# A change to a kernel

A Trainium2 kernel in raw Bass. Each change is traced through the code before it is run; then its result is given, and at the end why.

## The inputs

From the reference program:

~~~python
D_MODEL = 1024
BATCH = 1
SEQ = 256
DEPTH = 1
MEM_LEN = 256
NORM_EPS = 1e-6
SSD_HEAD_DIM = 64
SSD_HEADS = D_MODEL // SSD_HEAD_DIM
SSD_INNER = SSD_HEADS * SSD_HEAD_DIM
SSD_GROUPS = 4
SSD_HEADS_PER_GROUP = SSD_HEADS // SSD_GROUPS
SSD_STATE = 128
SSD_CONV = 4
SSD_CHUNK = 128
SSD_CONV_CH = SSD_INNER + 2 * SSD_GROUPS * SSD_STATE
FOX_HEAD_DIM = 128
FOX_HEADS = D_MODEL // FOX_HEAD_DIM
FOX_INNER = FOX_HEADS * FOX_HEAD_DIM
Q_BLOCK = 128
N_BRANCH = 2
IN_SPLITS = (SSD_INNER, SSD_CONV_CH, SSD_HEADS, FOX_INNER, FOX_INNER, FOX_INNER, FOX_HEADS, N_BRANCH * D_MODEL)
IN_COLS = sum(IN_SPLITS)
X_HEADS = 4
X_HEAD_DIM = D_MODEL // X_HEADS
N_EXPERTS = 32
TOP_K = 4
D_EXPERT = D_MODEL
SWIGLU_ALPHA = 1.702
SWIGLU_LIMIT = 7.0
EXPERT_BLOCK = 128
kernel_name = 'hybrid_ssd_fox_moe_layer'
~~~

The reference program's inputs, by name, type and shape:

~~~text
x: float32 [1, 256, 1024]
mem: float32 [1, 256, 1024]
norm_mix_g: float32 [1, 1024]
w_in: float32 [1, 1024, 8216]
conv_w: float32 [1, 4, 2048]
conv_b: float32 [1, 2048]
dt_bias: float32 [1, 16]
a_log: float32 [1, 16]
d_skip: float32 [1, 16]
ssd_norm_g: float32 [1, 1024]
w_ssd_branch: float32 [1, 1024, 1024]
b_forget: float32 [1, 8]
w_fox_branch: float32 [1, 1024, 1024]
b_gates: float32 [1, 2, 1024]
w_out: float32 [1, 1024, 1024]
norm_cross_g: float32 [1, 1024]
norm_mem_g: float32 [1, 1024]
w_cross_q: float32 [1, 1024, 1024]
w_cross_kv: float32 [1, 1024, 2048]
w_cross_o: float32 [1, 1024, 1024]
norm_ffn_g: float32 [1, 1024]
w_router: float32 [1, 1024, 32]
b_router: float32 [1, 32]
w_expert_in: float32 [1, 32, 1024, 2048]
b_expert_in: float32 [1, 32, 2048]
w_expert_out: float32 [1, 32, 1024, 1024]
b_expert_out: float32 [1, 32, 1024]
norm_final_g: float32 [1024]
~~~

## The kernel

This version passes the check below. Parts that the changes do not touch are left out, as marked.

~~~python
from contextlib import ExitStack
import numpy as np
import concourse.bass as bass
from concourse import mybir
D = 1024
S = 256
P = 128
KT = D // P
TB = S // P
SSD_H, SSD_P = 16, 64
SSD_G = 4
FOX_H = 8
# ... lines 13 to 24 left out
LIMIT, ALPHA = 7.0, 1.702
# ... lines 26 to 33 left out
def layer_program(nc, x, mem, norm_mix_g, w_in, conv_w, conv_b, dt_bias, a_log, d_skip, ssd_norm_g,
# ... lines 35 to 42 left out
    def add(name, w, col0, *numbers):
# ... lines 44 to 60 left out
    NU = len(units)
    ON_ACT = {"xbc", "z", "q", "gate", "cq"}
    BY_TOKEN = {"v", "cv"}
    def unit(name, n):
        return next(u for u, (a, b, _) in enumerate(units) if (a, b) == (name, n))
    def drained(u):
        act = units[u][0] in ON_ACT
        return act, sum((units[v][0] in ON_ACT) == act for v in range(u + 1))
# ... lines 69 to 73 left out
    PJ = 3
    with ExitStack() as ctx:
# ... lines 76 to 82 left out
        def page(n, count=PAGE, at=0):
            return arena[:, n * PAGE + at:n * PAGE + at + count]
        def tiles(ap, n):
            return ap.rearrange("p (c t) -> p c t", c=n)
        def rounded(name, first, shape):
            return nc.alloc_sbuf_tensor_at(name, shape, f32r, offset=arena_at + 4 * PAGE * first)
        xin = tiles(page(0), TB)
        memin = tiles(page(1), TB)
        xb = tiles(page(2, 16 * 260), 16)
        cbm = tiles(page(4, 1536, 64), SSD_G)
        PT = page(4, 384, 64)
        xc = tiles(page(5, 2 * PAGE), 16)
        zs = tiles(page(8), KT)
        xdt = tiles(page(9), TB)
        qT, kT, V = tiles(page(0), KT), tiles(page(1), KT), tiles(page(7), TB)
        dm = [page(2, 384, 384 * j) for j in range(4)]
        ytmp = [page(3, 256, 256 * j) for j in range(2)]
        gate = tiles(page(2, 2 * PAGE), 16)
        merged = tiles(page(5), KT)
        mtmp = tiles(page(0), KT)
        ft = [page(4, 384, 448 + 384 * j) for j in range(2)]
        negc = page(4, 384, 1216)
        kxT, Vx, qx = tiles(page(6), KT), tiles(page(7), TB), tiles(page(20), KT)
# ... lines 106 to 112 left out
        for name, first in (("A", 16), ("B", 18), ("C", 8)):
            splits[name] = [rounded(f"{name}_{part}", first + j, [P, KT, S]) for j, part in enumerate(("hi", "lo"))]
        A_, B_, C_ = splits["A"], splits["B"], splits["C"]
        muT = tiles(page(20), KT)
        sq = tiles(page(21), KT)
        hT = tiles(page(22), KT)
        xtok = tiles(page(22), TB)
        uT = tiles(page(23), KT)
        def w_at(at, n):
            return page(12, n, at)
        xgs, xgT, glu = (w_at(512 * j, 512) for j in range(3))
        sgT, sg = w_at(1536, 256), w_at(1792, 256)
        sig, lin, actT, ys = (w_at(2048 + 512 * j, 512) for j in range(4))
        spare = page(13)
        outsb = tiles(page(1), TB)
# ... lines 128 to 132 left out
        head_sums = tiles(page(18, 2 * PAGE), SSD_H)
        fox_sums = tiles(page(23), FOX_H)
# ... lines 135 to 137 left out
        raw, sp, af = (tiles(late[:, at:at + 48], TB) for at in (1280, 1328, 1376))
        dt = tiles(late[:, 1424:1456], TB)
# ... lines 140 to 143 left out
        b1raw = tiles(page(1), 2)
# ... lines 145 to 152 left out
        tri = sb("tri", [P, 384])
        c_d = sb("c_d", [P, 1])
        c_s = sb("c_s", [P, P])
        eps = sb("eps", [P, 1])
        prm = sb("prm", [P, 144])
        brt = sb("brt", [P, NE])
        wrt = sb("wrt", [P, KT, NE])
        actok = sb("actok", [P, TB, 24])
        st = sb("st", [P, TB])
# ... lines 162 to 167 stand in the diff
        iotai = sb("iotai", [P, 2, NI], i32)
        islot = sb("islot", [P, 2, NI])
        ifurther = sb("ifurther", [NE, 2, NI])
        fulls = sb("fulls", [NE, MAX_EXTRA])
        rowi = sb("rowi", [P, 1], i32)
        rowf = sb("rowf", [P, 1])
        tab = sb("tab", [P, 25 * 64])
        table_at = iter(range(0, 25 * 64, 64))
# ... lines 176 to 181 stand in the diff
        chosen_at = table(4)
        lg_part = chosen_at
        chosen = chosen_at.rearrange("p (b k e) -> p b k e", b=TB, k=TOPK)
        posT = chosen_at[0:NE, :]
        pe2, pb2 = table(1, NE), table(1, NE)
        taken = by_block(chosen_at[:, 0:64])
        v8, i8f = (tiles(ap, TB) for ap in (lambda t: (t[:, 0:16], t[:, 16:32]))(table(1)))
# ... lines 189 to 200 left out
        ps = ctx.enter_context(nc.psum_tensor("ps", [P, 8, 512], f32))
# ... lines 202 to 206 left out
        w_done = sem("w_done")
        a_hi_ready, a_lo_ready = sem("a_hi_ready"), sem("a_lo_ready")
        act_drained, dve_drained = sem("act_drained"), sem("dve_drained")
        consts, dsk_ready = sem("consts"), sem("dsk_ready")
        pool_chain, dve_chain, act_chain = sem("pool_chain"), sem("dve_chain"), sem("act_chain")
        prm_psum, prm_ready = sem("prm_psum"), sem("prm_ready")
        tr_psum, tr_copied, tr_squared = sem("tr_psum"), sem("tr_copied"), sem("tr_squared")
        squared = sem("squared")
        sq_summed = sem("sq_summed")
        ms_psum, ms_root, st_ready, ms_rows, normed, normed_tiles = (sem("ms_psum"), sem("ms_root"), sem("st_ready"),
# ... lines 217 to 238 left out
        tok_psum, tok_ready = sem("tok_psum"), sem("tok_ready")
        wrt_ready, pos_psum, gt_ready = sem("wrt_ready"), sem("pos_psum"), sem("gt_ready")
        lg_psum, top_ready, ex_ready, msk_ready = (
            sem("lg_psum"), sem("top_ready"), sem("ex_ready"), sem("msk_ready"))
# ... lines 243 to 251 left out
        last_loaded = [[sem(f"last_loaded{b}_{k}") for k in range(4)] for b in range(2)]
# ... lines 253 to 255 left out
        h_psum, glu_ready, sig_ready, act_ready = (sem("h_psum"), sem("glu_ready"),
# ... lines 257 to 305 left out
        def _(sp_):
            for half in range(2):
                cols = slice(512 * half, 512 * (half + 1))
                sp_.dma_start(xin[:, :, cols], x[0][:, cols].rearrange("(b p) d -> p b d", p=P)).then_inc(ld_xs[half], 16)
# ... lines 310 to 343 left out
            sp_.wait_ge(w_done, 2 * unit("cq", 3) + 2)
# ... lines 345 to 352 left out
            sp_.wait_ge(w_done, 2 * unit("cv", 3) + 2)
# ... lines 354 to 360 left out
            sp_.wait_ge(w_lo_ready, 2 * (NU - 1))
            piece(6, 0)
            sp_.wait_ge(w_lo_ready, 2 * NU)
            piece(6, 1)
            sp_.wait_ge(w_done, 2 * (NU - 1))
            piece(5, 0)
            sp_.wait_ge(w_done, 2 * NU)
# ... lines 368 to 371 left out
            sp_.wait_ge(ms_psum, 2)
# ... lines 373 to 413 left out
            for tb in range(TB):
                for half in range(2):
                    cols = slice(512 * half, 512 * (half + 1))
                    sp_.wait_ge(out_ready, 4 if tb else half + 1)
# ... lines 418 to 420 left out
        def _(pool):
            done = [0]
            def link(ins):
                done[0] += 1
                ins.then_inc(pool_chain, 1)
                pool.wait_ge(pool_chain, done[0])
            nc.gpsimd.memset(ident[:, :], 0.0).then_inc(pool_chain, 1)
            nc.gpsimd.memset(tri[:, :], 1.0).then_inc(pool_chain, 1)
# ... lines 429 to 434 left out
            nc.gpsimd.memset(eps[:, :], EPS).then_inc(consts, 1)
            for at in (0, 256):
                nc.gpsimd.affine_select(out=tri[:, at:at + P], in_=tri[:, at:at + P], compare_op=ALU.is_ge,
                                        fill=0.0, base=0, pattern=[[1, P]], channel_multiplier=-1).then_inc(consts, 1)
                nc.gpsimd.affine_select(out=fmask[:, at:at + P], in_=fmask[:, at:at + P], compare_op=ALU.is_ge,
# ... lines 440 to 442 left out
            link(nc.gpsimd.iota(iotai[:, :, :], pattern=[[0, 2], [1, NI]], base=0, channel_multiplier=0))
            nc.gpsimd.tensor_copy(iota[:, :, :], iotai[:, :, :]).then_inc(consts, 1)
            link(nc.gpsimd.iota(rowi[:, :], pattern=[[0, 1]], base=0, channel_multiplier=1))
# ... lines 446 to 454 left out
            link(nc.gpsimd.memset(halves[:, :], 0.0))
            for h in range(2):
                rows = slice(64 * h, 64 * (h + 1))
                link(nc.gpsimd.memset(halves[rows, rows], 1.0))
            nc.gpsimd.tensor_scalar(islot[:, :, :], iota[:, :, :], -NO_SLOT, None, ALU.add).then_inc(pool_chain, 1)
            for b in range(2):
                nc.gpsimd.tensor_scalar(ifurther[:, b, :], iota[0:NE, 0, :], float(b - NE), None, ALU.add).then_inc(pool_chain, 1)
# ... lines 462 to 471 left out
            nc.gpsimd.tensor_tensor(wrt[:, :, :], wrt[:, :, :],
                                    prm[:, G_FFN:G_FFN + KT].unsqueeze(2).to_broadcast([P, KT, NE]),
                                    ALU.mult).then_inc(wrt_ready, 1)
            pool.wait_ge(cb_ready, SSD_G)
            def group_squares(g):
                pool.wait_ge(gsq, 2 * g + 2)
                nc.gpsimd.tensor_tensor(sq[:, 2 * g, :], sq[:, 2 * g, :], sq[:, 2 * g + 1, :], ALU.add).then_inc(gsq_summed, 1)
            for h in range(SSD_H):
                if h in (7, 11, 15):
                    group_squares((h - 7) // 4)
                pool.wait_ge(s_exp, h + 1)
                nc.gpsimd.tensor_tensor(dm[h % 4], dm[h % 4], cbm[:, h // 4, :], ALU.mult).then_inc(s_mt, 1)
            group_squares(3)
            for n in range(2):
# ... lines 486 to 492 stand in the diff
            idn = ident[:, :]
            def transposes(src, n):
                for j in range(4):
                    if n:
                        pe.wait_ge(tr_copied, 4 * (n - 1) + j + 1)
                    elif j % 2 == 0:
                        pe.wait_ge(ld_xs[j // 2], 16)
                    for c in (2 * j, 2 * j + 1):
                        for tb in range(TB):
                            at = (c % 2) * S + tb * P
                            last = nc.tensor.transpose(ps[:, 4 + j, at:at + P], src[:, tb, c * P:(c + 1) * P], idn)
                    last.then_inc(tr_psum, 1)
            def mean_squares(squares, count, summed=0):
                for c in range(KT):
                    if summed and 1 <= c <= 5:
                        continue
                    if summed and c == 0:
                        pe.wait_ge(sq_summed, summed)
                    elif c % 2 == 0:
                        pe.wait_ge(squares, count + c // 2 + 1)
                    for tb in range(TB):
                        last = mm(ps[:, 3, 508 + tb:509 + tb], sq[:, c, tb * P:(tb + 1) * P], c_d[:, 0:1],
                                  start=(c == 0 and tb == 0), stop=(c == KT - 1), skip_group_check=True)
                last.then_inc(ms_psum, 1)
            def inverse_rows(n):
                pe.wait_ge(st_ready, n + 1)
                for tb in range(TB):
                    last = mm(ps[:, 3, tb * P:(tb + 1) * P], st[:, tb:tb + 1].to_broadcast([P, P]), idn,
                              start=True, stop=True)
                last.then_inc(ms_rows, 1)
            def project(name, n, act, ready=None, between=None):
                u = unit(name, n)
                a_hi, a_lo = act
                if u >= PJ:
                    on_act, count = drained(u - PJ)
                    pe.wait_ge(act_drained if on_act else dve_drained, count)
                def tile_ready(k):
# ... lines 530 to 536 stand in the diff
                        for k in range(KT):
                            wh, wl = w_hi[:, slots, k, :], w_lo[:, slots, k, :]
                            mm(o, a_hi[:, k, rows], wh, start=(k == 0), stop=False)
                            mm(o, a_hi[:, k, rows], wl, start=False, stop=False)
                            last = mm(o, a_lo[:, k, rows], wh, start=False, stop=(k == KT - 1))
                    else:
# ... lines 543 to 550 left out
                        if j == 0:
                            last.then_inc(w_done, 1)
                            if between:
                                between()
                last.then_inc(w_done, 2 if name in BY_TOKEN else 1)
# ... lines 556 to 565 left out
            for _ in range(6):
                mm(ps[:, 7, 0:S], idn, tri[:, 0:S], start=True, stop=True)
# ... lines 568 to 596 left out
            for j in range(4):
                tb, half = j // 2, j % 2
                pe.wait_ge(xc_ready, 4 * (half + 1))
                for c in range(4):
                    last = nc.tensor.transpose(ps[:, 4 + j, c * P:(c + 1) * P],
                                               xc[:, 4 * half + c, tb * P:(tb + 1) * P], idn)
# ... lines 603 to 607 left out
            mm(ps[:, 3, 64:88], tri[:, 0:P], af[:, 0, :], start=True, stop=True)
            mm(ps[:, 3, 96:120], tri[:, P:2 * P], af[:, 0, :], start=True, stop=False)
            mm(ps[:, 3, 96:120], tri[:, 0:P], af[:, 1, :], start=False, stop=True)
            mm(ps[0:24, 3, 256:512], af[:, 0, :], tri[:, 0:S], start=True, stop=False)
            mm(ps[0:24, 3, 256 + P:512], af[:, 1, :], tri[:, 0:P], start=False, stop=True).then_inc(cum_psum, 1)
# ... lines 613 to 644 left out
            on_act, count = drained(unit("k", 3))
            pe.wait_ge(dve_drained, count)
            pe.wait_ge(act_drained, drained(unit("q", 3))[1])
# ... lines 648 to 650 left out
            for tb in range(TB):
                for g in range(SSD_G):
                    last = mm(ps[:, 5, 4 * tb + g:4 * tb + g + 1], sq[:, 2 * g, tb * P:(tb + 1) * P], c_g[:, 0:1],
# ... lines 654 to 659 left out
            for g in range(SSD_G):
                for tb in range(TB):
                    at = (g % 2) * S + tb * P
                    last = mm(ps[:, 3 + 2 * (g // 2), at:at + P], gst[:, tb, g:g + 1].to_broadcast([P, P]), idn,
                              start=True, stop=True)
            last.then_inc(g_rows, 1)
            for h in range(1, FOX_H + 1):
# ... lines 667 to 674 left out
                for j in range(3):
                    last = nc.tensor.transpose(ps[:, 3, j * P:(j + 1) * P], ft[y % 2][:, j * P:(j + 1) * P], idn)
# ... lines 677 to 694 left out
            project("ck", 1, B_, between=lambda: mean_squares(squared, 0, 1))
# ... lines 696 to 701 left out
            for h in range(X_H + 1):
                if h < X_H:
                    if h == 0:
                        pe.wait_ge(dve_drained, drained(unit("ck", 3))[1])
                    if h >= 2:
                        pe.wait_ge(x_exp, 2 * (h - 1))
                    pe.wait_ge(act_drained, drained(unit("cq", h))[1])
# ... lines 709 to 714 left out
                if h >= 1:
                    pe.wait_ge(x_norm, 2 * h)
                    for m in range(TB):
                        for b in range(TB):
                            at = m * S + b * P
                            last = nc.tensor.transpose(ps[:, 3, at:at + P],
                                                       xp[y % 2][:, b * S + m * P:b * S + (m + 1) * P], idn)
# ... lines 722 to 724 left out
                if h >= 1:
                    pe.wait_ge(dve_drained, drained(unit("cv", y))[1])
                    pe.wait_ge(xpt_copied, y + 1)
                    if y >= 2:
                        pe.wait_ge(ox_lo, y - 1)
                    for j in range(2):
                        for m in range(TB):
                            last = mm(ps[:, 4 + y % 2, j * S:(j + 1) * S],
# ... lines 733 to 740 stand in the diff
                return last
            def by_token(c):
                for tb in range(TB):
                    last = mm(ps[:, 4 + 2 * tb + c // 4, (c % 4) * P:(c % 4 + 1) * P],
                              hT[:, c, tb * P:(tb + 1) * P], idn, start=(c % 4 == 0), stop=False,
                              skip_group_check=True)
                    if c % 4 == 3:
                        last.then_inc(tok_psum, 1)
            def first_logits():
                pe.wait_ge(dve_drained, drained(unit("co", 1))[1])
                pe.wait_ge(wrt_ready, 1)
                for c in range(4):
                    last = mm(ps[32 * c:32 * (c + 1), 0, P:P + S], wrt[:, c, :], hT[:, c, :], start=True, stop=True)
                last.then_inc(parts_psum, 1)
            def third_logits():
                pe.wait_ge(parts_copied, 2)
                for tb in range(TB):
# ... lines 758 to 767 stand in the diff
                        last = mm(ps[:, 3, 508 + tb:509 + tb], sq[:, c, tb * P:(tb + 1) * P], c_d[:, 0:1],
                                  start=(c == 0 and tb == 0), stop=(c == KT - 1), skip_group_check=True)
                return last
            project("co", 0, A_, (ox_lo, 0, 2))
            project("co", 1, A_)
# ... lines 773 to 796 stand in the diff
                mm(ps[0:1, 3, 1:2], tri[0:NE, P:P + 1], ec[:, 1:2], start=True, stop=True).then_inc(off_psum, 1)
            def further_rows():
                pe.wait_ge(table_ready, 1)
                for n, table_ in enumerate((posm, gt)):
                    if n:
                        pe.wait_ge(gt_ready, 1)
                    for tb in range(TB):
                        last = nc.tensor.transpose(ps[0:NE, 3, S * n + tb * P:S * n + (tb + 1) * P], table_[:, tb, :], idn)
# ... lines 805 to 816 left out
            def gather(i1):
                pe.wait_ge(sel_ready, 2 * i1)
                for tb in range(TB):
                    for half in range(2):
                        last = mm(ps[64 * half:64 * (half + 1), 2, :], sel[:, 64 * tb:64 * (tb + 1)],
                                  xtok[:, tb, 512 * half:512 * (half + 1)], start=(tb == 0), stop=(tb == TB - 1))
                last.then_inc(xg_psum, 1)
            def gathered_transposes(i1):
                first = type(i1) is int and i1 == 1
                pe.wait_ge(xg_copied, i1 + (0 if first else 1))
                for m in range(4):
                    if first and m == 2:
# ... lines 829 to 835 stand in the diff
                    for half in range(2):
                        rows = slice(64 * half, 64 * (half + 1))
                        last = mm(ps[:, 4 + 2 * tb + half, :], sgT[rows, tb * P:(tb + 1) * P], ys[rows, :],
                                  start=False, stop=bool(each), skip_group_check=True)
                    if each:
                        last.then_inc(each, 1)
# ... lines 842 to 844 left out
            pe.wait_ge(tok_ready, 4)
# ... lines 846 to 852 left out
            def weights_in(i, parts):
                first = type(i) is int and i == 0
                pe.wait_ge(xgt_ready, i + (1 if first else 2))
                for s in range(2):
                    for h in range(2):
# ... lines 858 to 862 left out
                        for c in range(2):
# ... lines 864 to 869 left out
                            for b in range(2):
                                for half in range(2):
                                    columns = w_c[:, b * DE:(b + 1) * DE].rearrange("p (q a m) -> p q a m", a=2, m=4)
                                    last = mm(ps[64 * half:64 * (half + 1), b, :], xg_cols[:, 2 * h + c, s, :],
                                              columns[:, :, half, :], start=False, stop=(s + h + c == 3), skip_group_check=True)
# ... lines 875 to 889 left out
            def gates(i):
                pe.wait_ge(sg_ready, 2 * i + 2)
                if type(i) is int and i == TABLES_AT:
                    pe.wait_ge(item_ready, 1)
                for tb in range(TB):
                    last = nc.tensor.transpose(ps[:, 3, tb * P:(tb + 1) * P], sg[:, tb * P:(tb + 1) * P], idn)
                last.then_inc(sgt_psum, 1)
# ... lines 897 to 903 stand in the diff
                bias(1)
                pe.wait_ge(at_ready, i + 1)
                bias(0)
            def weights_out(i, parts):
                pe.wait_ge(at_ready, i + 1)
# ... lines 909 to 915 left out
            def out_pass(cols, bank, w, h, c):
                for half in range(2):
                    at = D * c + 512 * half
                    last = mm(ps[64 * half:64 * (half + 1), bank, :], cols[:, c, h, :], w[:, at:at + 512],
# ... lines 920 to 931 left out
            def last_two(i):
                def out_piece(b, cols, bank, k):
                    pe.wait_ge(last_loaded[b][k], 16)
                    for c in (2 * (k % 2), 2 * (k % 2) + 1):
                        last = out_pass(cols, bank, e_half(PIECES + b, k // 2), k // 2, c)
# ... lines 937 to 1005 left out
        def _(act):
            A = nc.scalar.activation
            done = [0]
            def link(ins):
                done[0] += 1
                ins.then_inc(act_chain, 1)
                act.wait_ge(act_chain, done[0])
            def squares(n, src):
                for tb in range(TB):
                    A(page(21, D, D * tb), src[:, tb, :], ACT.Square, accum_out=smal[:, tb, 2:3]).then_inc(tr_squared, 1)
            def root(n):
                act.wait_ge(*((tr_squared, 2), (tr_squared, 4), (ms_psum, 1), (ms_psum, 2))[n])
# ... lines 1018 to 1020 left out
                if n < 2:
                    A(st[:, :], smal[:, :, 2], ACT.Sqrt, scale=1.0 / D, bias=eps[:, :]).then_inc(ms_root, 1)
                else:
                    A(st[:, :], ps[:, 3, 508:508 + TB], ACT.Sqrt, bias=eps[:, :]).then_inc(ms_root, 1)
# ... lines 1025 to 1029 left out
            def split_tile(u, j):
                p = 2 * u + j
                act.wait_ge(w_loaded[u % 2], 16 * (u // 2 + 1))
                if p >= 4:
                    act.wait_ge(w_done, p - 3)
                A(w_hi[:, p % 4, :, :], raw_w[u % 2][:, :, j * P:(j + 1) * P], ACT.Copy).then_inc(w_hi_ready, 1)
# ... lines 1036 to 1038 left out
            def split_pair(name, src, dst, ready, count, step, j):
                act.wait_ge(ready, count + step * (j + 1))
                A(dst[0][:, 2 * j:2 * j + 2, :], src[:, 2 * j:2 * j + 2, :], ACT.Copy).then_inc(a_hi_ready, 1)
# ... lines 1042 to 1048 left out
            def drain(name, n):
# ... lines 1050 to 1052 left out
                act.wait_ge(w_done, 2 * u + 2)
                bank = ps[:, u % PJ, :]
# ... lines 1055 to 1069 left out
            for at, src in ((CW, conv_w[0].rearrange("k (c p) -> (k c) p", p=P)),
# ... lines 1071 to 1076 left out
                act.dma_start(prow[at:at + src.shape[0], :], src).then_inc(ld_prm, 16)
# ... lines 1078 to 1081 left out
            for half in range(2):
                act.wait_ge(ld_xs[half], 16)
# ... lines 1084 to 1088 left out
            for n in range(8):
# ... lines 1090 to 1097 left out
                for c in (2 * n, 2 * n + 1):
                    A(xc[:, c, :], xb[:, c, 1:1 + S], ACT.Copy, scale=prm[:, CW + c:CW + c + 1]).then_inc(conv_begun, 1)
# ... lines 1100 to 1104 left out
            A(df_part, ps[:, 5, 0:S], ACT.Copy).then_inc(parts_copied, 1)
# ... lines 1106 to 1123 left out
            for h in range(SSD_H + 3):
# ... lines 1125 to 1129 left out
                if h >= 3 and h % 2 == 1:
                    c = (h - 3) // 2
                    act.wait_ge(gated, c + 1)
                    A(sq[:, c, :], zs[:, c, :], ACT.Square).then_inc(gsq, 1)
            def exps(h):
                act.wait_ge(f_score, 4 * h + 4)
                t = ft[h % 2]
                A(t[:, 0:P], t[:, 0:P], ACT.Exp, bias=mx[:, h % 2, 0:1], accum_out=rsum[:, h % 2, 0:1]).then_inc(f_exp, 1)
                A(t[:, P:384], t[:, P:384], ACT.Exp, bias=mx[:, h % 2, 1:2], accum_out=rsum[:, h % 2, 1:2]).then_inc(f_exp, 1)
# ... lines 1139 to 1142 left out
            A(gst[:, :, :], ps[:, 5, 0:TB * SSD_G].rearrange("p (a b) -> p a b", a=TB), ACT.Sqrt, bias=eps[:, :]).then_inc(g_root, 1)
# ... lines 1144 to 1147 left out
            for h in range(1, FOX_H + 1):
                split_weights(unit(*FOX_FILL[h]) + 1)
# ... lines 1150 to 1157 left out
                A(PT, ps[:, 3, 0:384], ACT.Copy).then_inc(pt_copied, 1)
# ... lines 1159 to 1162 left out
                A(C_[0][:, y, :], ps[:, 5, 0:S], ACT.Copy).then_inc(yf_hi, 1)
                if h == 7:
                    act.wait_ge(act_drained, drained(unit("gate", 7))[1])
# ... lines 1166 to 1169 left out
            for n in range(4):
                step("fox", n)
                if n == 0:
                    act.wait_ge(w_done, 2 * unit("ssd", 3) + 2)
                    split_act("mu", muT, B_, normed, 2, 0)
                act.wait_ge(merge_made, n + 1)
                A(A_[0][:, 2 * n:2 * n + 2, :], merged[:, 2 * n:2 * n + 2, :], ACT.Copy).then_inc(a_hi_ready, 1)
            step("ck", 0)
            act.wait_ge(ld_b1, 64)
            for h in range(2):
                rows = slice(64 * h, 64 * (h + 1))
                A(b1p[rows, :, :].rearrange("p b (q m) -> p b q m", m=4),
                  b1raw[rows, :, :].rearrange("p b (q h m) -> p b q h m", h=2, m=4)[:, :, :, h, :], ACT.Copy).then_inc(b1_rounded, 1)
            def pair_square(name, n):
                act.wait_ge(dve_drained, drained(unit(name, n))[1])
                A(sq[:, 2 * n:2 * n + 2, :], hT[:, 2 * n:2 * n + 2, :], ACT.Square).then_inc(squared, 1)
            for n in range(4):
                step("out", n)
                if n:
                    pair_square("out", n - 1)
            pair_square("out", 3)
# ... lines 1191 to 1197 left out
            for h in range(X_H + 1):
                y = h - 1
                if h < X_H:
# ... lines 1201 to 1203 left out
                    for b in range(TB):
                        A(xp[h % 2][:, S * b:S * (b + 1)], ps[:, 6 + h % 2, S * b:S * (b + 1)], ACT.Exp,
                          bias=mx[:, h % 2, b:b + 1], accum_out=rsum[:, h % 2, b:b + 1]).then_inc(x_exp, 1)
                if h >= 1:
# ... lines 1208 to 1210 left out
                    A(xPT, ps[:, 3, :], ACT.Copy).then_inc(xpt_copied, 1)
                if h < X_H:
                    step("cv", h)
                if h >= 1:
                    act.wait_ge(xo_psum, y + 1)
                    A(A_[0][:, 2 * y:2 * y + 2, :].rearrange("p a b -> p (a b)"), ps[:, 4 + y % 2, :], ACT.Copy).then_inc(ox_hi, 1)
            step("co", 0)
            for n in range(4):
                if n < 3:
                    step("co", n + 1)
# ... lines 1221 to 1241 stand in the diff
            act.wait_ge(xg_psum, 1)
            for q in range(2):
                A(gathered_half(xgs, q), gathered_half(ps[:, 2, :], q), ACT.Copy).then_inc(xg_copied, 1)
            act.wait_ge(meta_ready, 1)
            n_items = act.value_load(meta[0:1, NI:NI + 1], min_val=NE, max_val=MAX_ITEMS)
            def sigmoid(i):
                act.wait_ge(glu_ready, i + 1)
                A(sig, glu, ACT.Sigmoid, scale=ALPHA).then_inc(sig_ready, 1)
            def gates(i):
                act.wait_ge(sgt_psum, i + 1)
                A(sgT, ps[:, 3, 0:S], ACT.Copy).then_inc(sgt_ready, 1)
            def acts(i, to=actT):
                act.wait_ge(at_psum, i + 1)
                A(to, ps[:, 0, :], ACT.Copy).then_inc(at_ready, 1)
            def result(i, bank=3):
                act.wait_ge(y_psum, i + 1)
                A(ys, ps[:, bank, :], ACT.Copy).then_inc(y_ready, 1)
# ... lines 1259 to 1267 left out
            A(posT[:, :], ps[0:NE, 3, 0:S], ACT.Copy).then_inc(ptr_ready, 1)
            A(gtT[:, :], ps[0:NE, 3, S:2 * S], ACT.Copy).then_inc(ptr_ready, 1)
            act.wait_ge(item_psum, 1)
            act.wait_ge(gt_ready, 1)
            A(ipos[:, :, further], ps[:, 3, 256:320].rearrange("p (a b) -> p a b", a=2), ACT.Copy)
            A(igate[:, :, further], ps[:, 3, 320:384].rearrange("p (a b) -> p a b", a=2), ACT.Copy)
            A(meta[0:1, 0:NI], ps[0:1, 3, 384:384 + NI], ACT.Copy).then_inc(item_ready, 1)
# ... lines 1275 to 1281 left out
            A(warm, eps[:, :], ACT.Sqrt)
# ... lines 1283 to 1286 left out
            with act.If(n_items > NE):
# ... lines 1288 to 1290 left out
                A(warm, eps[:, :], ACT.Sqrt)
            for tb in range(TB):
# ... lines 1293 to 1295 left out
                A(outsb[:, tb, :], ps[:, 4 + 2 * tb:6 + 2 * tb, :].rearrange("p a b -> p (a b)"), ACT.Square,
                  accum_out=smal[:, tb, 2:3]).then_inc(f_sq, 1)
                act.wait_ge(f_sq, tb + 1)
                A(smal[:, tb, 3:4], smal[:, tb, 2:3], ACT.Sqrt, scale=1.0 / D, bias=eps[:, :]).then_inc(f_root, 1)
            act.wait_ge(f_inverse, 2)
            A(outsb[:, 1, 0:512], xgs, ACT.Copy, scale=smal[:, 1, 1:2]).then_inc(out_ready, 1)
        @block.vector
        def _(dve):
            V_ = nc.vector
            done = [0]
            def link(ins):
                done[0] += 1
                ins.then_inc(dve_chain, 1)
                dve.wait_ge(dve_chain, done[0])
            def inverse(n):
                dve.wait_ge(ms_root, n + 1)
                V_.reciprocal(st[:, :], st[:, :]).then_inc(st_ready, 1)
# ... lines 1313 to 1317 left out
            def apply_norm(n, src, dst, gain, name=None, pair=None):
                dve.wait_ge(ms_rows, n + 1)
                for c in range(KT):
                    ins = V_.scalar_tensor_tensor(out=dst[:, c, :], in0=src[:, c, :],
# ... lines 1322 to 1355 left out
            def drain(name, n):
# ... lines 1357 to 1359 left out
                dve.wait_ge(w_done, 2 * u + 2)
                bank = ps[:, u % PJ, :]
# ... lines 1362 to 1371 left out
                elif name == "ssd":
                    ins = V_.tensor_tensor(merged[:, pair, :], two, gate[:, pair, :], ALU.mult)
                elif name == "fox":
                    link(V_.tensor_tensor(mtmp[:, pair, :], two, gate[:, 8 + 2 * n:10 + 2 * n, :], ALU.mult))
                    ins = V_.tensor_tensor(merged[:, pair, :], merged[:, pair, :], mtmp[:, pair, :], ALU.add)
                else:
                    ins = V_.tensor_tensor(hT[:, pair, :], hT[:, pair, :], two, ALU.add)
                ins.then_inc(dve_drained, 1)
                if name == "fox":
                    dve.wait_ge(dve_drained, drained(u)[1])
# ... lines 1382 to 1390 left out
            def conv(n):
                pair = (2 * n, 2 * n + 1)
                for tap in range(1, 4):
                    for c in pair:
                        if tap == 1:
                            dve.wait_ge(conv_begun, c + 1)
                        else:
                            dve.wait_ge(dve_chain, done[0] - 1 if tap == 2 or c == pair[0] else done[0])
                        ins = V_.scalar_tensor_tensor(out=xc[:, c, :], in0=xb[:, c, 1 + tap:1 + tap + S],
                                                      scalar=prm[:, CW + 16 * tap + c:CW + 16 * tap + c + 1],
                                                      in1=xc[:, c, :], op0=ALU.mult, op1=ALU.add)
                        if tap < 3:
                            ins.then_inc(dve_chain, 1)
# ... lines 1404 to 1431 left out
            for j in range(4):
                tb, half = j // 2, j % 2
                dve.wait_ge(xdt_psum, j + 1)
                V_.tensor_tensor(xdt[:, tb, 512 * half:512 * (half + 1)].rearrange("p (h e) -> p h e", e=64),
                                 ps[:, 4 + j, :].rearrange("p (h e) -> p h e", e=64),
                                 dt[:, tb, 8 * half:8 * half + 8].unsqueeze(2).to_broadcast([P, 8, 64]),
                                 ALU.mult).then_inc(xdt_ready, 1)
# ... lines 1439 to 1442 left out
            for g in range(SSD_G):
                dve.wait_ge(cb_psum, g + 1)
                V_.tensor_tensor(cbm[:, g, :], ps[:, 4 + g, 0:384], tri[:, :], ALU.mult).then_inc(cb_ready, 1)
# ... lines 1446 to 1448 left out
            for h in range(SSD_H + 3):
# ... lines 1450 to 1460 left out
                if h >= 3 and h % 2 == 1:
                    c = (h - 3) // 2
                    dve.wait_ge(sy_psum, 2 * c + 2)
                    V_.scalar_tensor_tensor(out=ytmp[c % 2], in0=xc[:, c, :], scalar=dsk[:, c:c + 1],
                                            in1=ps[:, 6 + c % 2, 0:S], op0=ALU.mult, op1=ALU.add).then_inc(y_read, 1)
                    dve.wait_ge(y_read, c + 1)
                    V_.tensor_tensor(zs[:, c, :], ytmp[c % 2], zs[:, c, :], ALU.mult).then_inc(gated, 1)
            def scores(h):
# ... lines 1469 to 1479 left out
                V_.scalar_tensor_tensor(out=t[:, 0:P], in0=sc[:, 0:P], scalar=actok[:, 0, r:r + 1], in1=negc[:, 0:P],
                                        op0=ALU.add, op1=ALU.add).then_inc(f_score, 1)
                V_.scalar_tensor_tensor(out=t[:, P:384], in0=sc[:, P:384], scalar=actok[:, 1, r:r + 1],
                                        in1=negc[:, P:384], op0=ALU.add, op1=ALU.add).then_inc(f_score, 1)
                dve.wait_ge(f_score, 4 * h + 2)
                V_.reduce_max(mx[:, h % 2, 0:1], t[:, 0:P], AX.X, negate=True).then_inc(f_score, 1)
                V_.reduce_max(mx[:, h % 2, 1:2], t[:, P:384], AX.X, negate=True).then_inc(f_score, 1)
            def probabilities(h):
# ... lines 1488 to 1490 left out
                V_.tensor_scalar(t[:, 0:P], t[:, 0:P], rinv[:, h % 2, 0:1], None, ALU.mult).then_inc(f_norm, 1)
                V_.tensor_scalar(t[:, P:384], t[:, P:384], rinv[:, h % 2, 1:2], None, ALU.mult).then_inc(f_norm, 1)
# ... lines 1493 to 1501 left out
            for c in range(KT):
                g = c // 2
                V_.scalar_tensor_tensor(out=zs[:, c, :], in0=zs[:, c, :], scalar=prm[:, G_SSD + c:G_SSD + c + 1],
                                        in1=ps[:, 3 + 2 * (g // 2), (g % 2) * S:(g % 2) * S + S],
                                        op0=ALU.mult, op1=ALU.mult).then_inc(y_normed, 1)
            for h in range(1, FOX_H + 1):
                if 1 < h < FOX_H:
                    scores(h)
                split_weights(unit(*FOX_FILL[h]) + 1)
# ... lines 1511 to 1525 left out
            for n in range(4):
                split_weights(unit("fox", n) + 1)
# ... lines 1528 to 1536 left out
            for h, at in enumerate((32, 96)):
                rows = slice(at, at + 32)
# ... lines 1539 to 1543 left out
            link(last)
            for n in range(4):
                step("out", n)
            split_weights(unit("ck", 2))
# ... lines 1548 to 1550 left out
            def norm_pair(j):
                for c in (2 * j, 2 * j + 1):
                    ins = V_.scalar_tensor_tensor(out=uT[:, c, :], in0=hT[:, c, :], scalar=prm[:, G_CROSS + c:G_CROSS + c + 1],
                                                  in1=ps[:, 3, 0:S], op0=ALU.mult, op1=ALU.mult)
# ... lines 1555 to 1557 left out
            split_weights(unit("ck", 3))
# ... lines 1559 to 1563 left out
            split_weights(unit("cq", 0))
# ... lines 1565 to 1569 left out
            for h in range(X_H + 1):
                if h < X_H:
                    dve.wait_ge(x_psum, h + 1)
                    V_.tensor_reduce(mx[:, h % 2, :], ps[:, 6 + h % 2, :].rearrange("p (a b) -> p a b", a=2), AX.X,
                                     ALU.max, negate=True).then_inc(x_max, 1)
                    dve.wait_ge(x_exp, 2 * h + 2)
                    link(V_.reciprocal(rinv[:, h % 2, :], rsum[:, h % 2, :]))
                    for b in range(TB):
                        t = xp[h % 2][:, S * b:S * (b + 1)]
                        V_.tensor_scalar(t, t, rinv[:, h % 2, b:b + 1], None, ALU.mult).then_inc(x_norm, 1)
                    step("cv", h)
                if h >= 1:
                    y = h - 1
                    dve.wait_ge(ox_hi, h)
# ... lines 1584 to 1591 stand in the diff
            for tb in range(TB):
                last = V_.scalar_tensor_tensor(out=lg[:, tb, :], in0=ps[:, 0, 2 * NE + NE * tb:2 * NE + NE * (tb + 1)], scalar=st[:, tb:tb + 1],
                                               in1=brt[:, :], op0=ALU.mult, op1=ALU.add)
            link(last)
            for tb in range(TB):
                last = V_.max(v8[:, tb, :], lg[:, tb, :])
            link(last)
            link(V_.memset(v8[:, :, TOPK:8], NO_LOGIT))
            for tb in range(TB):
                last = V_.match_replace(taken[:, tb, :], v8[:, tb, :], lg[:, tb, :], NO_LOGIT)
            link(last)
            last = V_.tensor_tensor(msk[:, :, :], taken[:, :, :], lg[:, :, :], ALU.not_equal)
            V_.tensor_scalar(smal[:, :, 0], v8[:, :, 0], -1.0, None, ALU.mult).then_inc(top_ready, 1)
# ... lines 1605 to 1609 left out
            def bias_row(i):
                V_.tensor_scalar(selb[:, :], halves[:, :], pe1x[:, bass.ds(i, 1)], None, ALU.mult).then_inc(selb_ready, 1)
            def gathered_columns(i1):
                dve.wait_ge(xgt_psum, i1 + 1)
                V_.tensor_tensor(xgT.rearrange("p (m a j) -> p m a j", m=4, a=2),
                                 ps[:, 2, :].rearrange("p (m a j) -> p m a j", m=4, a=2),
                                 prm[:, 136:144].rearrange("p (m a) -> p m a", m=4).unsqueeze(3).to_broadcast([P, 4, 2, SLOTS]),
                                 ALU.mult).then_inc(xgt_ready, 1)
            dve.wait_ge(pos_psum, 1)
            dve.wait_ge(msk_ready, 1)
            V_.scalar_tensor_tensor(out=posm, in0=msk[:, :, :], scalar=-(NO_SLOT + 1.0),
                                    in1=ps[:, 0, 0:2 * NE].rearrange("p (a b) -> p a b", a=2),
# ... lines 1622 to 1627 stand in the diff
            V_.scalar_tensor_tensor(out=ec[:, 4:4 + MAX_EXTRA], in0=fulls[:, :], scalar=ec[:, 0:1], in1=tri[0:NE, P:P + MAX_EXTRA],
                                    op0=ALU.is_lt, op1=ALU.mult, accum_out=ec[:, 1:2]).then_inc(extra_ready, 1)
            for q in range(2):
                dve.wait_ge(xgt_psum, q + 1)
                V_.tensor_tensor(xgT[:, q * S:(q + 1) * S].rearrange("p (m a j) -> p m a j", m=2, a=2),
                                 ps[:, 3 - q, S:2 * S].rearrange("p (m a j) -> p m a j", m=2, a=2),
                                 prm[:, 136 + 4 * q:140 + 4 * q].rearrange("p (m a) -> p m a", m=2).unsqueeze(3).to_broadcast([P, 2, 2, SLOTS]),
                                 ALU.mult).then_inc(xgt_ready, 1)
            dve.wait_ge(extra_ready, 1)
            dve.wait_ge(off_psum, 1)
            V_.tensor_scalar(meta[0:1, NI:NI + 1], ps[0:1, 3, 1:2], float(NE), None, ALU.add).then_inc(meta_ready, 1)
            V_.tensor_copy(ec[:, 3:4], ps[0:NE, 3, 0:1])
            link(V_.tensor_tensor(ec[:, 2:3], ps[0:NE, 3, 0:1], ec[:, 1:2], ALU.subtract))
            link(V_.tensor_scalar(pe2[:, :], ifurther[:, 0, :], ec[:, 3:4], None, ALU.is_lt))
            link(V_.scalar_tensor_tensor(out=pe2[:, :], in0=ifurther[:, 0, :], scalar=ec[:, 2:3], in1=pe2[:, :],
                                         op0=ALU.is_ge, op1=ALU.mult))
            V_.scalar_tensor_tensor(out=pb2[:, :], in0=ifurther[:, 1, :], scalar=ec[:, 2:3], in1=pe2[:, :],
                                    op0=ALU.subtract, op1=ALU.mult)
            V_.tensor_tensor(pe1[:, :], pe2[:, :], ident[0:NE, 0:NI], ALU.add).then_inc(table_ready, 1)
# ... lines 1647 to 1650 left out
            for tb in range(TB):
                last = V_.scalar_tensor_tensor(out=gt[:, tb, :], in0=em[:, tb, :], scalar=1.0, in1=msk[:, tb, :],
                                               op0=ALU.mult, op1=ALU.mult, accum_out=smal[:, tb, 1:2])
            link(last)
            link(V_.reciprocal(smal[:, :, 1], smal[:, :, 1]))
            for tb in range(TB):
                last = V_.tensor_scalar(gt[:, tb, :], gt[:, tb, :], smal[:, tb, 1:2], None, ALU.mult)
# ... lines 1658 to 1661 left out
            def item(i):
                dve.wait_ge(xg_psum, i + 1)
                selection(i + 1, i + 2)
                for tb in range(TB):
                    V_.tensor_scalar(sg[:, P * tb:P * (tb + 1)], islot[:, :, :].rearrange("p a b -> p (a b)"),
# ... lines 1667 to 1674 stand in the diff
                dve.wait_ge(sig_ready, i + 1)
                V_.tensor_tensor(lin, lin, sig, ALU.mult).then_inc(act_ready, 1)
                bias_row(i + 1)
            for i in range(TABLES_AT + 1):
                item(i)
# ... lines 1680 to 1692 left out
            V_.tensor_tensor(xgs, ps[:, 6, :], gfin[:, 0:512], ALU.mult).then_inc(f_ahead, 1)
            for tb in range(TB):
# ... lines 1695 to 1697 left out
                for half in range(tb, 2):
                    cols = slice(512 * half, 512 * (half + 1))
                    V_.scalar_tensor_tensor(out=outsb[:, tb, cols], in0=ps[:, 4 + 2 * tb + half, :], scalar=smal[:, tb, 1:2],
                                            in1=gfin[:, cols], op0=ALU.mult, op1=ALU.mult).then_inc(out_ready, 1)
# ... lines 1702 to 1718 left out
~~~

## The check

Each version is built for the chip and then run in the instruction-level simulator with its race detector on. The run must end, and the outputs must be finite and agree with the reference within bounds. A version can fail by a data race, a semaphore race, a deadlock, NaN or inf, wrong values, a read of memory that it has not written, or a refusal by the build. The simulator fills memory that was never written with NaN and refuses most reads of bytes that still belong to an earlier tile.

## Change 1, to the kernel above

~~~diff
--- before.py
+++ after.py
@@ -162,6 +162,7 @@
         gst = sb("gst", [P, TB, SSD_G])
         mx = sb("mx", [P, 2, 2])
         warm = st[:, 0:1]
+        warm_root = mx[:, 0, 0:1]
         rsum = sb("rsum", [P, 2, 2])
         rinv = sb("rinv", [P, 2, 2])
         iota = sb("iota", [P, 2, NI])
@@ -176,6 +177,8 @@
         def table(n, rows=P):
             at = [next(table_at) for _ in range(n)][0]
             return tab[0:rows, at:at + 64 * n]
+        def by_quarter(ap):
+            return ap.rearrange("p (j m) -> p m j", m=4)
         def by_block(ap):
             return ap.rearrange("p (b n) -> p b n", b=TB)
         lg, em, msk = (by_block(table(1)) for _ in range(3))
@@ -486,7 +489,12 @@
                 for pair in (1, 2):
                     pool.wait_ge(squared, 4 * n + pair + 1)
                     link(nc.gpsimd.tensor_tensor(sq[:, 0:2, :], sq[:, 0:2, :], sq[:, 2 * pair:2 * pair + 2, :], ALU.add))
-                nc.gpsimd.tensor_tensor(sq[:, 0, :], sq[:, 0, :], sq[:, 1, :], ALU.add).then_inc(sq_summed, 1)
+                last = nc.gpsimd.tensor_tensor(sq[:, 0, :], sq[:, 0, :], sq[:, 1, :], ALU.add)
+                if n:
+                    link(last)
+                    pool.wait_ge(squared, 8)
+                    last = nc.gpsimd.tensor_tensor(sq[:, 0, :], sq[:, 0, :], sq[:, 6, :], ALU.add)
+                last.then_inc(sq_summed, 1)
         @block.tensor
         def _(pe):
             mm = nc.tensor.matmul
@@ -530,7 +538,7 @@
                     if ready and k % ready[2] == 0:
                         pe.wait_ge(ready[0], ready[1] + k // ready[2] + 1)
                 for j in range(2):
-                    o = ps[:, u % PJ, j * 256:(j + 1) * 256]
+                    o = ps[:, (u - j) % PJ if u == NU - 1 else u % PJ, j * 256:(j + 1) * 256]
                     if name in BY_TOKEN:
                         pe.wait_ge(w_lo_ready, 2 * u + 2)
                         slots, rows = slice(2 * (u % 2), 2 * (u % 2) + 2), slice(j * P, (j + 1) * P)
@@ -733,8 +741,8 @@
                                       Vx[:, m, (2 * y + j) * P:(2 * y + j + 1) * P],
                                       xPT[:, m * S:(m + 1) * S], start=(m == 0), stop=(m == TB - 1))
                     last.then_inc(xo_psum, 1)
-            def logits(n):
-                for c in (2 * n, 2 * n + 1):
+            def logits(chunks):
+                for c in chunks:
                     for tb in range(TB):
                         last = mm(ps[:, 0, 2 * NE + NE * tb:2 * NE + NE * (tb + 1)], hT[:, c, tb * P:(tb + 1) * P], wrt[:, c, :],
                                   start=False, stop=(c == KT - 1), skip_group_check=True)
@@ -758,10 +766,7 @@
                     mm(ps[:, 0, 2 * NE + NE * tb:2 * NE + NE * (tb + 1)], lg_part[:, tb * P:(tb + 1) * P], stack[:, :],
                        start=(tb == 0), stop=False, skip_group_check=True)
                 pe.wait_ge(dve_drained, drained(unit("co", 2))[1])
-                logits(2)
-            def keep_clock(bank, n):
-                for _ in range(n):
-                    mm(ps[:, bank, 0:S], idn, tri[:, 0:S], start=True, stop=True)
+                logits((4, 5))
             def square_sums(chunks):
                 for c in chunks:
                     for tb in range(TB):
@@ -773,24 +778,25 @@
             project("co", 2, A_)
             first_logits()
             project("co", 3, A_, between=third_logits)
-            for c in (0, 1):
-                by_token(c)
             pe.wait_ge(sq_summed, 2)
             square_sums((0,))
             pe.wait_ge(dve_drained, drained(unit("co", 3))[1])
-            logits(3).then_inc(lg_psum, 1)
-            pe.wait_ge(squared, 8)
-            square_sums((6, 7)).then_inc(ms_psum, 1)
-            for c in range(2, 8):
+            logits((6,))
+            by_token(0)
+            pe.wait_ge(squared, 9)
+            square_sums((7,)).then_inc(ms_psum, 1)
+            pe.wait_ge(dve_drained, drained(unit("co", 3))[1] + 1)
+            logits((7,)).then_inc(lg_psum, 1)
+            for c in range(1, 6):
                 by_token(c)
-            keep_clock(2, 1)
             pe.wait_ge(msk_ready, 1)
             mm(ps[:, 0, 0:NE], tri[:, 0:P], msk[:, 0, :], start=True, stop=True)
             mm(ps[:, 0, NE:2 * NE], tri[:, P:2 * P], msk[:, 0, :], start=True, stop=False)
             mm(ps[:, 0, NE:2 * NE], tri[:, 0:P], msk[:, 1, :], start=False, stop=True).then_inc(pos_psum, 1)
+            for c in (6, 7):
+                by_token(c)
             mm(ps[0:NE, 3, 0:1], msk[:, 0, :], tri[:, P:P + 1], start=True, stop=False)
             mm(ps[0:NE, 3, 0:1], msk[:, 1, :], tri[:, P:P + 1], start=False, stop=True).then_inc(cnt_psum, 1)
-            keep_clock(2, 1)
             def offsets():
                 pe.wait_ge(extra_ready, 1)
                 mm(ps[0:NE, 3, 0:1], tri[0:NE, 0:NE], ec[:, 1:2], start=True, stop=True)
@@ -829,7 +835,7 @@
                         last.then_inc(xgt_psum, 1)
                         pe.wait_ge(xg_copied, 2)
                     bank, at = (3, 2 * P + m * P) if first and m < 2 else (2, m * P)
-                    last = nc.tensor.transpose(ps[:, bank, at:at + P], xgs[:, m:512:4], idn)
+                    last = nc.tensor.transpose(ps[:, bank, at:at + P], xgs[:, m * P:(m + 1) * P], idn)
                 last.then_inc(xgt_psum, 1)
             def scatter(each=None):
                 for tb in range(TB):
@@ -897,7 +903,7 @@
             def acts(i):
                 pe.wait_ge(act_ready, i + 1)
                 for m in range(4):
-                    last = nc.tensor.transpose(ps[:, 0, m * P:(m + 1) * P], lin[:, m:512:4], idn)
+                    last = nc.tensor.transpose(ps[:, 0, m * P:(m + 1) * P], lin[:, m * P:(m + 1) * P], idn)
                 last.then_inc(at_psum, 1)
             def next_bias(i):
                 pe.wait_ge(selb_ready, i + 2)
@@ -1221,21 +1227,28 @@
                 if n == 2:
                     act.wait_ge(parts_psum, 2)
                     A(lg_part, ps[:, 0, P:P + S], ACT.Copy).then_inc(parts_copied, 1)
-                pair_square("co", n)
+                if n < 3:
+                    pair_square("co", n)
+            A(warm_root, eps[:, :], ACT.Sqrt)
+            for c in (6, 7):
+                act.wait_ge(dve_drained, drained(unit("co", 3))[1] + c - 6)
+                A(sq[:, c, :], hT[:, c, :], ACT.Square).then_inc(squared, 1)
             root(3)
-            def tokens(tb):
-                for half in range(2):
-                    act.wait_ge(tok_psum, 2 * half + 2)
-                    A(xtok[:, tb, 512 * half:512 * (half + 1)], ps[:, 4 + 2 * tb + half, :], ACT.Copy,
-                      scale=st[:, tb:tb + 1]).then_inc(tok_ready, 1)
+            def tokens(tb, half):
+                act.wait_ge(tok_psum, 4 if half else 2)
+                if tb:
+                    act.wait_ge(pos_psum, 1)
+                A(tiles(xtok[:, tb, 512 * half:512 * (half + 1)], 4), by_quarter(ps[:, 4 + 2 * tb + half, :]), ACT.Copy,
+                  scale=st[:, tb:tb + 1]).then_inc(tok_ready, 1)
             act.wait_ge(st_ready, 4)
-            tokens(0)
-            tokens(1)
+            tokens(0, 0)
+            tokens(1, 0)
+            tokens(0, 1)
             act.wait_ge(top_ready, 1)
             for tb in range(TB):
                 A(em[:, tb, :], lg[:, tb, :], ACT.Exp, bias=smal[:, tb, 0:1]).then_inc(ex_ready, 1)
             def gathered_half(row, q):
-                return row.rearrange("p (j m) -> p j m", m=4)[:, :, 2 * q:2 * q + 2]
+                return row[:, q * S:(q + 1) * S]
             def gathered_copy(i1):
                 act.wait_ge(xg_psum, i1)
                 A(xgs, ps[:, 2, :], ACT.Copy).then_inc(xg_copied, 1)
@@ -1584,8 +1597,12 @@
                     V_.tensor_tensor(A_[1][:, 2 * y:2 * y + 2, :].rearrange("p a b -> p (a b)"), ps[:, 4 + y % 2, :],
                                      A_[0][:, 2 * y:2 * y + 2, :].rearrange("p a b -> p (a b)").bitcast(f32),
                                      ALU.subtract).then_inc(ox_lo, 1)
-            for n in range(4):
+            for n in range(3):
                 step("co", n)
+            u = unit("co", 3)
+            for j in range(2):
+                dve.wait_ge(w_done, 2 * u + 1 + j)
+                V_.tensor_tensor(hT[:, 6 + j, :], hT[:, 6 + j, :], ps[:, (u - j) % PJ, j * S:(j + 1) * S], ALU.add).then_inc(dve_drained, 1)
             inverse(3)
             dve.wait_ge(lg_psum, 1)
             dve.wait_ge(st_ready, 4)
@@ -1622,6 +1639,9 @@
                                     op0=ALU.mult, op1=ALU.add).then_inc(posm_ready, 1)
             dve.wait_ge(posm_ready, 1)
             selection(0, 1)
+            dve.wait_ge(tok_psum, 4)
+            V_.tensor_scalar(tiles(xtok[:, 1, 512:1024], 4), by_quarter(ps[:, 7, :]), st[:, 1:2], None,
+                             ALU.mult).then_inc(tok_ready, 1)
             bias_row(0)
             dve.wait_ge(cnt_psum, 1)
             link(V_.tensor_copy(ec[:, 0:1], ps[0:NE, 3, 0:1]))
@@ -1667,8 +1687,8 @@
                                      ipos[:, tb, bass.ds(i, 1)], igate[:, tb, bass.ds(i, 1)],
                                      ALU.is_equal, ALU.mult).then_inc(sg_ready, 1)
                 dve.wait_ge(h_psum, i + 1)
-                V_.tensor_scalar(glu, ps[:, 0, :], LIMIT, None, ALU.min).then_inc(glu_ready, 1)
-                V_.tensor_scalar(lin, ps[:, 1, :], LIMIT, -LIMIT, ALU.min, ALU.max).then_inc(dve_chain, 1)
+                V_.tensor_scalar(tiles(glu, 4), by_quarter(ps[:, 0, :]), LIMIT, None, ALU.min).then_inc(glu_ready, 1)
+                V_.tensor_scalar(tiles(lin, 4), by_quarter(ps[:, 1, :]), LIMIT, -LIMIT, ALU.min, ALU.max).then_inc(dve_chain, 1)
                 dve.wait_ge(dve_chain, 2 * i + (done[0] + 1))
                 V_.scalar_tensor_tensor(out=lin, in0=lin, scalar=1.0, in1=glu, op0=ALU.add, op1=ALU.mult).then_inc(dve_chain, 1)
                 dve.wait_ge(dve_chain, 2 * i + (done[0] + 2))
~~~

### Trace

1. The hunks in order.
   - `warm_root = mx[:, 0, 0:1]` is a new alias.
   - `by_quarter` is a new view, `p (j m) -> p m j`.
   - Pool's second pass adds `sq[:, 6]` into `sq[:, 0]` before `sq_summed`.
   - `project` puts half j=1 of unit NU-1 in bank `(u-1) % 3`.
   - `logits` takes a list of chunks, and `keep_clock` goes.
   - The PE tail is reordered over banks 0, 3 and 4-7, with `squared` 9 and one extra `dve_drained`.
   - The PE transposes of `xgs` and `lin` become contiguous.
   - ACT squares chunks 6 and 7 singly. `tokens(tb, half)` permutes, and `gathered_half` becomes contiguous.
   - DVE drains co 3 by halves and writes the last quarter of `xtok`. It also writes `glu` and `lin` permuted.

2. `warm_root`: does ACT destroy a live `mx`? DVE last writes `mx[:, 0, :]` at cross head 2, and the ACT Exps read it as bias. ACT issues the new Sqrt after that loop, whose last `act.wait_ge(xo_psum, y + 1)` follows PE's wait for `x_norm` and DVE's for `x_exp`, so the Exps are complete. DVE's write came before the Exps that read it. No printed later line reads `mx`. `eps` is written by Pool in setup and has long been read by earlier ACT roots. Closed.

3. Banks of co 3. The splits are 256 columns wide: xbc 8, z 4, q/k/v 12, gate 8, ssd/fox/out 12, ck/cq/cv/co 16, which gives 60. The unit list itself is left out, but `first_logits` using bank 0 after co 1 fits: co 1 = 57 is bank 0, co 2 = 58 is bank 1, co 3 = 59 is bank 2. Half 0 therefore goes to bank 2, columns 0:256, and half 1 to bank 1, columns 256:512. Is bank 1 still being read for co 2? Between the halves `between()` runs `third_logits`, which holds `pe.wait_ge(dve_drained, drained(unit("co", 2))[1])`. That wait precedes the first half-1 matmul, whose start flag clears bank 1. Bank 2 is covered by the entry wait on co 0.

4. DVE's drain. At j=0 it waits `w_done` 2u+1 = 119, which PE posts on the last matmul of half 0. It reads `ps[:, 2, 0:256]` while PE writes bank 0 (`third_logits`) and then bank 1. At j=1 it waits 120 and reads `ps[:, 1, 256:512]`, matching `(u - j) % PJ`. PE's next writes are in banks 3, 0, 4 and 6. No bank is shared. `hT[:, 6]` and `hT[:, 7]` are disjoint, and each instruction has one PSUM input. The skipped `step("co", 3)` could also have split weights. Its body is left out, but the printed calls `split_weights(unit("fox", n) + 1)` run one unit ahead, and no unit follows co 3.

5. Counts of `dve_drained`. Call the old final value N. Half 0 now gives N and half 1 gives N+1. ACT waits N for chunk 6 and N+1 for chunk 7. PE waits N before `logits((6,))` and N+1 before `logits((7,))`. The by_token calls for chunks 6 and 7 come later on PE. Only DVE increments this semaphore, so no wait can be met by a different increment.

6. Counts of `squared`. The out units give 1-4, co 0..2 give 5, 6 and 7, chunk 6 gives 8 and chunk 7 gives 9. Pool with n=1 waits 6 and 7 for the pairs, adds `sq[:, 1]`, links, waits 8 and adds `sq[:, 6]`. The Trainium skill's GPSIMD page says that consecutive Pool instructions are no barrier between its cores; here `link(last)` supplies the wait anyway. Each instruction gets one increment, since `last` is rebound. For n=0 the instruction sequence is as before, and `mean_squares` still takes chunks 6 and 7 itself.

7. The sum itself: `square_sums((0,))` starts bank 3 with chunks 0-6 folded in, and `square_sums((7,))` after `squared` 9 adds chunk 7 and stops. Eight chunks, each once. The matmuls between go to banks 0, 4 and 6, so no start clears bank 3. For tb=1 the start flag is off, but the tb=0 start cleared the whole bank, so it overwrites. Is there a loop of waits? PE waits `sq_summed` 2, Pool waits `squared` 8, ACT waits N, and DVE waits `w_done` 119, already posted. No cycle.

8. Bank 0 logits: chunks 4 and 5, then 6, then 7, all without start after the stack matmul. `lg_psum` follows chunk 7. DVE reads columns 64:128 only after `lg_psum`. The position matmuls restart bank 0 after `msk_ready`, and the mask depends on `lg`.

9. `xtok` and `hT` share page 22; this is the dangerous part. `hT[:, c]` covers columns 256c..256c+255, and `xtok[:, tb, 512*half:]` covers chunks 4tb+2half and the next.
   - `tokens(0, 0)` overwrites chunks 0 and 1. It waits `tok_psum` 2, so PE has finished c=3. Closed.
   - `tokens(1, 0)` overwrites chunks 4 and 5. `tok_psum` 2 would not suffice, as by_token(4) and (5) may still read. The added `act.wait_ge(pos_psum, 1)` covers it: PE issues c=1..5, then the position matmuls, and the skill's TensorE page states that matmuls complete in program order.
   - `tokens(0, 1)` overwrites chunks 2 and 3 after `tok_psum` 4.
   - DVE overwrites chunks 6 and 7 after `tok_psum` 4. PE had waited `squared` 9 before that, so ACT's squares of those chunks are also over.

10. Banks during those reads: ACT reads bank 4 while PE writes 5 and 7 for c≥4. It reads bank 6 after `pos_psum`, while PE writes 5, 7 and 3. ACT bank 5 and DVE bank 7 come after the last by_token. Each starts at c%4==0 with the other columns' bits cleared, so the order 0, then 1..5, then 6, 7 keeps all blocks. The scatter into 4-7 follows `tok_ready` 4.

11. `tok_ready` is now incremented three times by ACT and once by DVE. The printed wait is `pe.wait_ge(tok_ready, 4)`, and the total is exactly 4, so all writers must have finished. Other waits, if any, are in lines left out.

12. Can the new waits deadlock? ACT in `tokens(1, 0)` waits for `pos_psum`, PE for `msk_ready`, whose incrementing line is left out. The mask is made by DVE from `lg`, needing `lg_psum` and `st_ready` 4, and the latter comes from DVE's `inverse(3)`, which waits for ACT's `root(3)`, issued earlier. ACT's Exp and `ex_ready` enter only the later `gt`. DVE's wait for `tok_psum` 4 follows its `posm`, and PE needs only `msk_ready` to reach by_token(6) and (7). `cnt_psum` comes after them and DVE waits for it after its token copy. No cycle is visible.

13. `st` against `warm`: the later `A(warm, ...)` writes `st[:, 0]`, while DVE's copy reads `st[:, 1:2]`. ACT's own `tokens(0, 1)` precedes the printed later warm.

14. Permutation. `xtok` position 128m+j in a half holds feature 4j+m. The gather keeps columns, so `xgs[:, m*P:(m+1)*P]` is what `xgs[:, m:512:4]` was. `gathered_half` q holds m=2q and 2q+1: PE transposes m=0,1 after the first copy into bank 3, and m=2,3 after `xg_copied` 2. The gains by m still fit. Both `tiles(..., 4)` and `by_quarter` are [P, 4, 128]. All are fp32 reads of one PSUM bank, legal on both engines.

15. `glu` and `lin` are permuted alike, and the sigmoid and the products are elementwise and contiguous. The transposes of `lin[:, m*P:(m+1)*P]` give the old result. `dve_chain` increments per item are still two before the product. A second reader of `lin` in lines left out cannot be checked.

16. Dropping `keep_clock` removes writes to bank 2 only. No wait depended on them. `gather` writes bank 2 after N is seen by PE.

17. Weighing: no fault found. The riskiest access is ACT's write of `xtok[:, 1, 0:512]` over `hT` chunks 4 and 5, closed by `act.wait_ge(pos_psum, 1)`. Next is bank 1 for half 1, closed by the co 2 wait in `third_logits`. What remains is in the left-out bodies of `step` and of the waits on `tok_ready`. The forecast is a pass.

Verdict before the run: it passes the check (chance of passing: 86 in 100).

### Result

The version passed the check. It also gave the right result on a Trainium2 chip.

## Why change 1 passed

A near version failed with a data race:

~~~text
PsumBankConflict: PSUM bank conflict (core 0): DVE READ(ps) and the earlier PE WRITE(ps) both use PSUM bank 2, partitions 0-31, and nothing orders them: the earlier instruction is PE instruction #3121 and engine DVE is only synchronized with PE instructions through #3107.
Prior Instruction I-4099 :  PE Matmult out=[dt.float32@ps_set+1280:[[4096, 128], [1, 256]]] in=[dt.float32r@A_lo_53_set+512:[[2048, 128], [1, 256]], dt.float32r@w_hi_50_set+3328:[[4096, 128], [1, 128]]] start_tensor_calc=False stop_tensor_calc=False tile_size=(128, 128) tile_position=(0, 0) 
[cut]
~~~

From that version to this one:

~~~diff
--- before.py
+++ after.py
@@ -539,5 +539,5 @@
                         pe.wait_ge(ready[0], ready[1] + k // ready[2] + 1)
                 for j in range(2):
-                    o = ps[:, u % PJ, j * 256:(j + 1) * 256]
+                    o = ps[:, (u - j) % PJ if u == NU - 1 else u % PJ, j * 256:(j + 1) * 256]
                     if name in BY_TOKEN:
                         pe.wait_ge(w_lo_ready, 2 * u + 2)
@@ -1603,5 +1603,5 @@
             for j in range(2):
                 dve.wait_ge(w_done, 2 * u + 1 + j)
-                V_.tensor_tensor(hT[:, 6 + j, :], hT[:, 6 + j, :], ps[:, u % PJ, j * S:(j + 1) * S], ALU.add).then_inc(dve_drained, 1)
+                V_.tensor_tensor(hT[:, 6 + j, :], hT[:, 6 + j, :], ps[:, (u - j) % PJ, j * S:(j + 1) * S], ALU.add).then_inc(dve_drained, 1)
             inverse(3)
             dve.wait_ge(lg_psum, 1)
~~~

The easiest place to break is the split drain of the last projection unit. DVE now waits `w_done` at `2 * u + 1 + j`, so for j=0 it adds the first half of co 3 while PE can already be issuing the second half. With u = 59 that wait is 119, and `u % PJ` is bank 2.

In the near version both halves lay in bank 2. The message names a PE write at `ps_set+1280`, which is 2·512 + 256: bank 2, columns 256 onward, the second half. DVE was synchronized only through PE #3107, while the write is #3121. The unnamed DVE read is likely the j=0 add of columns 0:256. The columns are disjoint but the bank is shared, and the checker's message and the PSUM skill page both count by bank and quadrant. The page reports disjoint columns colliding on trn2; the near version on a chip is not run.

The line that prevents this is `o = ps[:, (u - j) % PJ if u == NU - 1 else u % PJ, ...]`, with the same index in DVE's add: half 1 goes to bank 1. That bank held co 2. `third_logits`, called between the halves, waits `drained(unit("co", 2))[1]` before PE goes on, so co 2 has been drained from it. The matmuls PE issues in between write bank 0, not bank 2.

The trace in hindsight. The forecast was right. Steps 3 and 4 decided it: they placed half 0 in bank 2 and half 1 in bank 1, found the co 2 wait between them, and matched DVE's two waits (119 and 120) to the two banks. The near version's address confirms bank 2 for unit 59. The unit total of 60 rested on a left-out list; the printed address agrees with it. Step 12 rested on the left-out line that increments `msk_ready`, step 4 on the left-out body of `step`, and step 15 on unseen readers of `lin`; the pass shows no deadlock and no wrong value from these. Step 17 ranked another access first and this bank second; the near run shows the bank choice was a real danger.

To carry over. When a wait is moved from the end of a PSUM tile to its first half, check that the half still being written by PE lies in another bank, not just other columns, and that the previous contents of that bank have been drained before the first write.
